# A change to a kernel

A Trainium2 kernel in Tile. Each change is traced through the code before it is run; then its result is given, and at the end why.

## The inputs

From the reference program:

~~~python
D_MODEL = 2048
BATCH = 1
SEQ = 256
DEPTH = 2
GRID_W = 64
CTX_LEN = 256
N_MIXERS = 3
EXPAND = 2
D_BRANCH = EXPAND * D_MODEL
FNET_GROUPS = 16
FNET_GROUP_DIM = D_BRANCH // FNET_GROUPS
ATTN_HEAD_DIM = 64
ATTN_Q_HEADS = D_BRANCH // ATTN_HEAD_DIM
ATTN_KV_HEADS = 8
ATTN_GROUP = ATTN_Q_HEADS // ATTN_KV_HEADS
WINDOW = 128
ATTN_BLOCK = 128
ROPE_BASE = 10000.0
GMLP_CHUNK = 128
GMLP_GROUPS = 16
GMLP_GROUP_DIM = D_BRANCH // GMLP_GROUPS
EPS = 1e-6
NEG_INF = -1e30
kernel_name = 'hybrid_fnet_swa_gmlp_prefix_dit'
_drawn_inputs = setup_inputs
def setup_inputs(seed: int = 0) -> dict:
    key = jax.random.key(seed)
    ks = jax.random.split(key, 18)
    n_of = [len(range(m, DEPTH, N_MIXERS)) for m in range(N_MIXERS)]
    kvw2 = 2 * ATTN_KV_HEADS * ATTN_HEAD_DIM
    def nrm(k, shape, s):
        return jax.random.normal(k, shape, jnp.float32) * s
    return {
        'x': nrm(ks[0], (BATCH, SEQ, D_MODEL), 1.0),
        'c': nrm(ks[1], (BATCH, D_MODEL), 1.0),
        'ctx': nrm(ks[2], (BATCH, CTX_LEN, D_MODEL), 1.0),
        'c_ctx': nrm(ks[3], (D_MODEL,), 1.0),
        'norm_g': 1.0 + nrm(ks[4], (DEPTH, D_MODEL), 0.02),
        'ada_w': nrm(ks[5], (DEPTH, D_MODEL, 3 * D_MODEL), 0.5 * D_MODEL ** -0.5),
        'ada_b': nrm(ks[6], (DEPTH, 3 * D_MODEL), 0.02),
        'w_out': nrm(ks[7], (DEPTH, D_BRANCH, D_MODEL), D_BRANCH ** -0.5),
        'fnet_w_in': nrm(ks[8], (n_of[0], D_MODEL, 2 * D_BRANCH), D_MODEL ** -0.5),
        'fnet_w_mix': nrm(ks[9], (n_of[0], FNET_GROUPS, FNET_GROUP_DIM, FNET_GROUP_DIM), FNET_GROUP_DIM ** -0.5),
        'attn_w_in': nrm(ks[10], (n_of[1], D_MODEL, 2 * D_BRANCH + kvw2), D_MODEL ** -0.5),
        'attn_sink': nrm(ks[11], (n_of[1], ATTN_Q_HEADS), 0.5),
        'gmlp_w_in': nrm(ks[12], (n_of[2], D_MODEL, 3 * D_BRANCH), D_MODEL ** -0.5),
        'gmlp_w_s': nrm(ks[13], (n_of[2], GMLP_GROUPS, GMLP_CHUNK, GMLP_CHUNK), GMLP_CHUNK ** -0.5),
        'gmlp_b_s': 1.0 + nrm(ks[14], (n_of[2], GMLP_GROUPS, GMLP_CHUNK), 0.02),
        'gmlp_ln_g': 1.0 + nrm(ks[15], (n_of[2], D_BRANCH), 0.02),
        'gmlp_ln_b': nrm(ks[16], (n_of[2], D_BRANCH), 0.02),
        'final_g': 1.0 + nrm(ks[17], (D_MODEL,), 0.02),
    }
def setup_inputs(seed=0):
    import zlib
    import numpy as np
    out = dict(_drawn_inputs(seed))
    spreads = {}
    factors = {'ctx': 4.084, 'norm_g': 8.0, 'ada_b': 4.499, 'attn_sink': 8.0, 'final_g': 2.823}
    for name, (base, spread) in spreads.items():
        noise = np.random.default_rng([zlib.crc32(name.encode()), seed]).standard_normal(out[name].shape)
        drawn = base * np.exp(spread * noise) if base else spread * noise
        out[name] = __import__('jax').numpy.asarray(drawn.astype(out[name].dtype))
    for name, factor in factors.items():
        out[name] = (out[name] * factor).astype(out[name].dtype)
    return out
~~~

## The kernel

This version passes the check below. Parts that the changes do not touch are left out, as marked.

~~~python
from contextlib import ExitStack, contextmanager, nullcontext
import numpy as np
import concourse.bass as bass
import concourse.tile as tile
from concourse import mybir
from concourse._compat import with_exitstack
from concourse.masks import make_identity
F32 = mybir.dt.float32
F32R = mybir.dt.float32r
F16 = mybir.dt.float16
AF = mybir.ActivationFunctionType
ALU = mybir.AluOpType
AX = mybir.AxisListType
P = 128
D = 2048
KT = D // P
DB = 4096
NB = DB // P
N = 256
G = 16
GD = 256
EPS = 1e-6
PS = 32768.0
I32 = mybir.dt.int32
@with_exitstack
def tile_dit(ctx: ExitStack, tc: tile.TileContext, a: dict, out: bass.AP):
    nc = tc.nc
    V, S, PE, GP = nc.vector, nc.scalar, nc.tensor, nc.gpsimd
    const = ctx.enter_context(tc.tile_pool(name="const", bufs=1))
    rawp = ctx.enter_context(tc.tile_pool(name="raw", bufs=3))
    wsp = ctx.enter_context(tc.tile_pool(name="ws", bufs=6))
    actp = ctx.enter_context(tc.tile_pool(name="act", bufs=33))
    pp = ctx.enter_context(tc.tile_pool(name="ps", bufs=8, space=bass.MemoryType.PSUM))
    dram = ctx.enter_context(tc.tile_pool(name="dram", bufs=1, space=bass.MemoryType.DRAM))
    def psum():
        return pp.tile([P, 512], F32, tag="ps", name="ps")
    def raw(src, q=None):
        t = rawp.tile([P, D], F32, tag="raw", name="raw")
        n = src.shape[-1]
        last_dma[0] = (q or nc.sync).dma_start(t[:, :n], src).ins
        return t
    last_dma = [None]
    def act(dt=F32):
        return actp.tile([P, 512], dt, tag="act", name="act")
    def cload(name, shape, q=None, pool=const):
        t = pool.tile(shape, F32, tag=name, name=name)
        (q or nc.gpsimd).dma_start(t, a[name])
        return t
    last_cast, last_sub = [None], [None]
    def split(h, l, src):
        last_cast[0] = S.copy(h, src).ins
        last_sub[0] = V.tensor_tensor(l, src, h.bitcast(F32), op=ALU.subtract).ins
    def half_split(t, i):
        h = wsp.tile([P, 1024], F32R, tag="ws", name="wh")
        l = wsp.tile([P, 1024], F32R, tag="ws", name="wl")
        split(h, l, t[:, i * 1024 : (i + 1) * 1024])
        return h, l
    def ws_split(t):
        return [half_split(t, i) for i in range(2)]
    def mm3(o, wh, wl, xh, xl, start, stop):
        PE.matmul(o, wh, xh, start=start, stop=False)
        PE.matmul(o, wh, xl, start=False, stop=False)
        return PE.matmul(o, wl, xh, start=False, stop=stop).ins
    def rsqrt(pool, src, w, tag, ahead=None, high=None):
        v = pool.tile([P, w], F32, tag=tag + "v", name=tag + "v")
        t = pool.tile([P, w], F32, tag=tag + "s", name=tag + "s")
        r = pool.tile([P, w], F32, tag=tag + "r", name=tag + "r")
        if ahead is None:
            V.tensor_scalar(v, src, 1.0 / D, EPS, op0=ALU.mult, op1=ALU.add)
        else:
            V.tensor_scalar(v, ahead, 1.0 / D, EPS, op0=ALU.mult, op1=ALU.add)
            V.scalar_tensor_tensor(v, src, 1.0 / D, v, op0=ALU.mult, op1=ALU.add).ins
        pow_end[0] = GP.tensor_tensor(r, v, mhalf[:, 0:w], op=ALU.pow).ins
        V.tensor_tensor(t, r, r, op=ALU.mult)
        V.scalar_tensor_tensor(t, t, -0.5, v, op0=ALU.mult, op1=ALU.mult)
        if high is not None:
            V.scalar_tensor_tensor(high, t, 1.5, r, op0=ALU.add, op1=ALU.mult)
        V.scalar_tensor_tensor(r, t, 1.5, r, op0=ALU.add, op1=ALU.mult)
        return r
    ident = const.tile([P, P], F32, name="ident")
    make_identity(nc, ident)
    ones = const.tile([P, 1], F32, name="ones")
    GP.memset(ones, 1.0)
    mhalf, pow_end = const.tile([P, 4], F32, name="mhalf"), [None]
    GP.memset(mhalf, -0.5)
    def bcast_rows(r4, dst):
        o = psum()
        for t in range(4):
            PE.matmul(o[:, t * P : (t + 1) * P], r4[:, t : t + 1].broadcast_to([P, P]), ident, start=True, stop=True)
        S.copy(dst, o)
    gs0 = const.tile([P, KT, 2], F32, name="gs0")
    sh0 = const.tile([P, KT, 2], F32, name="sh0")
    gt0 = const.tile([P, KT, 2], F32, name="gt0")
    gs1 = const.tile([P, KT, 2], F32, name="gs1")
    sh1 = const.tile([P, KT, 2], F32, name="sh1")
    gt1 = const.tile([P, KT, 1], F32, name="gt1")
    cc = cload("cc", [P, KT, 2], nc.sync)
    adab = cload("adab", [P, 2, 3, KT, 2], nc.scalar)
    ng = cload("ng", [P, 2, KT, 2], nc.scalar)
    S.activation(cc, cc, AF.Silu)
    fold_end = [None]
    def load_uh(g, kh, ld=raw, *until):
        return ld(a["wu"][g, kh], *until)[:, : 8 * 2 * 127].rearrange("p (k s c) -> p k s c", k=8, s=2)
    def fold_uh(v, g, kh):
        m = wsp.tile([P, 8, 127], F32, tag="ws", name="wm")
        fold_end[0] = V.tensor_tensor(m, v[:, :, 0, :], v[:, :, 1, :], op=ALU.subtract).ins
        if g < 2:
            t = wsp.tile([P, 8, 127], F32, tag="ws", name="wp")
            V.tensor_tensor(t, v[:, :, 0, :], v[:, :, 1, :], op=ALU.add)
            return t, m
        if kh == 0 and g > 2:
            V.tensor_tensor(v[:, :, 0, :], v[:, :, 0, :], v[:, :, 1, :], op=ALU.add)
        else:
            b = a["wu"][g, kh].rearrange("p (k s c) -> p k s c", k=8, s=2)[:, :, 1, :]
            nc.gpsimd.dma_start(out=v[:, :, 0, :], in_=b, accum_op=ALU.add)
        return v[:, :, 0, :], m
    def split_part(nm, t):
        l = wfp.tile([P, 8, 127], F32R, tag="wf", name=f"w{nm}l")
        h = wfp.tile([P, 8, 127], F32R, tag="wf", name=f"w{nm}h")
        split(h, l, t)
        return h, l
    def split_uh(v, m):
        return {"m": split_part("m", m), "p": split_part("p", v)}
    lay0 = ctx.enter_context(ExitStack())
    adap = lay0.enter_context(tc.tile_pool(name="ada", bufs=1))
    r_bc = adap.tile([P, 512], F32, name="r_bc")
    c32 = adap.tile([P, KT, 32], F32, name="c32")
    GP.memset(c32, 0.0)
    V.tensor_copy(c32[:, :, 0:2], cc)
    hx = []
# ... lines 131 to 133 left out
    sx = sta.enter_context(tc.tile_pool(name="sx", reuse_waits="tile", bufs=1))
    with tc.tile_pool(name="st", reuse_waits="tile", bufs=1, side="right") as st:
        xn = [sx.tile([P, D], F32, name=f"xn{t}") for t in range(4)]
        for t in range(4):
            nc.sync.dma_start(xn[t], a["x2"][t * P : (t + 1) * P, :])
        ss = st.tile([P, 4], F32, name="ss")
        rr = st.tile([P, 4], F32, name="rr")
        f0 = st.tile([P, KT, 2], F32, name="f0")
        sh16 = st.tile([P, KT, 2], F32, name="sh16")
        dump = st.tile([P, D], F32, tag="raw2", name="dump", bufs=2)
        sxd = std.enter_context(tc.tile_pool(name="sxd", reuse_waits="tile", bufs=1, side="right"))
        dm = sxd.tile([P, 2, N], F32, name="dm")
        nc.scalar.dma_start(dm, a["dmat"])
        dh = sxd.tile([P, 4, N], F32R, name="dh")
        dl = sxd.tile([P, 4, N], F32R, name="dl")
        for t in range(4):
# ... lines 150 to 152 left out
            V.tensor_scalar(dh[:, t], dm[:, t % 2], rr[:, t : t + 1], None, op0=ALU.mult)
            V.scalar_tensor_tensor(dl[:, t], dm[:, t % 2], rr[:, t : t + 1], dh[:, t].bitcast(F32), op0=ALU.mult, op1=ALU.subtract)
        ring = [["raw", -1] for _ in range(3)] + [["raw2", -1], ["raw2", 0]] + [["raw3", -1] for _ in range(2)]
        def raw_st(src, until, slots=7, kind=None):
            slot = min([r for r in ring[:slots] if kind in (None, r[0])], key=lambda r: r[1])
            slot[1] = until
            if slot[0] == "raw":
                return raw(src)
            t = (st if slot[0] == "raw2" else sxd).tile([P, D], F32, tag=slot[0], name=slot[0], bufs=2)
            nc.sync.dma_start(t[:, : src.shape[-1]], src)
            return t
        pe_end = [None]
        @contextmanager
        def pe_next():
            with tc.issue_after(pe_end[0]) if pe_end[0] else nullcontext():
                yield
        oa = [None]
        rows_end = [None]
        f0_end = [None]
        def ada_tile(i):
            nb, which, kg = i // 8, 1 - i // 4 % 2, i % 4
            t = raw_st(a["awp"][which, nb, kg], i / 2)
            if kg == 0:
                oa[0] = psum()
            for j in range(4):
                with pe_next():
                    r = PE.matmul(oa[0][j * 32 : (j + 1) * 32, :], c32[:, kg * 4 + j, :], t[:, j * 512 : (j + 1) * 512], start=kg == 0, stop=kg == 3)
            pe_end[0] = r.ins
        def ada_rows():
            rows = st.tile([P, 512], F32, tag="rows", name="rows")
            rows_end[0] = S.copy(rows, oa[0]).ins
            return rows
        def ada_fin(nb, which, rows):
            o2 = psum()
            with pe_next():
                for j in range(4):
                    r = PE.transpose(o2[:, j * P : (j + 1) * P], rows[:, j * P : (j + 1) * P], ident)
            pe_end[0] = r.ins
            kq = slice(nb * 4, nb * 4 + 4)
            dst = (sh0, gs0)[which][:, kq, :]
            V.tensor_reduce(dst, o2.rearrange("p (a j s) -> p a s j", a=4, j=4)[:, :, 0:2, :], axis=AX.X, op=ALU.add)
            V.tensor_tensor(dst, dst, adab[:, 0, which, kq], op=ALU.add)
            if which:
                V.scalar_tensor_tensor(dst, dst, 1.0, ng[:, 0, kq], op0=ALU.add, op1=ALU.mult)
        def fix_f0(nb):
            kq = slice(nb * 4, nb * 4 + 4)
            V.tensor_scalar(sh16[:, kq], sh0[:, kq], 16.0, None, op0=ALU.mult)
            V.tensor_tensor(f0[:, kq], f0[:, kq], gs0[:, kq], op=ALU.mult)
            V.tensor_tensor(f0[:, kq], f0[:, kq], sh16[:, kq], op=ALU.add)
            for k in range(nb * 4, nb * 4 + 4):
                h, l = hx[k]
                V.tensor_copy(h[:, :, 0], f0[:, k, :])
                f0_end[0] = V.tensor_tensor(l[:, :, 0], f0[:, k, :], h[:, :, 0].bitcast(F32), op=ALU.subtract).ins
        xs, od = {}, {}
        def x_split(nb, ss_=(0, 1)):
            for s in ss_:
                hl = [wsp.tile([P, 1024], F32R, tag="ws", name=n_) for n_ in ("xh", "xl")]
                for t in range(2):
                    h, l = (w[:, t * 512 : (t + 1) * 512] for w in hl)
                    x = xn[s * 2 + t][:, nb * 512 : (nb + 1) * 512]
                    if nb:
                        split(h, l, x)
                    else:
                        V.tensor_copy(h, x)
                        V.tensor_tensor(l, x, h.bitcast(F32), op=ALU.subtract)
                    xs[nb, s * 2 + t] = (h, l)
        def dft_unit(k, ss_=(0, 1)):
            nb, j = k // 4, k % 4
            if k not in od:
                od[k] = psum()
            q = slice(j * P, (j + 1) * P)
            for s, tt in [(s, tt) for s in ss_ for tt in range(2)]:
                t = s * 2 + tt
                h, l = xs[nb, t]
                with pe_next():
                    r = mm3(od[k][:, s * N : (s + 1) * N], h[:, q], l[:, q], dh[:, t, :], dl[:, t, :], tt == 0, tt == 1)
            pe_end[0] = r
        def evac_dft(k):
            o = od.pop(k)
            r = act()
            S.copy(r, o)
            V.tensor_copy(f0[:, k, :], o[:, 0::N])
            hx.append(r)
        scale_end, scale_act = [None], [None]
        def scale_hx(k):
            r = hx[k]
            h, l = act(F32R), act(F32R)
            for s in range(2):
                q = slice(s * N, (s + 1) * N)
                scale_act[0] = S.activation(h[:, q], r[:, q], AF.Copy, scale=gs0[:, k, s : s + 1]).ins
                scale_end[0] = V.scalar_tensor_tensor(l[:, q], r[:, q], gs0[:, k, s : s + 1], h[:, q].bitcast(F32), op0=ALU.mult, op1=ALU.subtract).ins
            hx[k] = (h.rearrange("p (s j) -> p s j", s=2), l.rearrange("p (s j) -> p s j", s=2))
        ou = [{}, {}, {}]
# ... lines 246 to 261 left out
        def sp_step(k):
            if k == 0:
                ou[0]["s"] = psum()[0:32, 0:260].rearrange("p (s j) -> p s j", s=2)
            h, l = hx[k]
            q = slice(k * 32, (k + 1) * 32)
            return mm3(ou[0]["s"], sph[:, q], spl[:, q], h[:, :, 0:130], l[:, :, 0:130], k == 0, k == KT - 1)
# ... lines 268 to 274 left out
        def fill_pe(n):
            for _ in range(n):
                g, nm, k = fill.pop(0)
                with pe_next():
                    r = sp_step(k) if nm == "s" else u_step(g, nm, k)
            pe_end[0] = r
# ... lines 281 to 283 left out
        def opening_step(p):
# ... lines 285 to 293 left out
            if p < 2:
                for k in range(4):
                    dft_unit(k, (p,))
                    if p:
                        evac_dft(k)
            elif us_:
                for k in us_:
                    dft_unit(k, (0,))
            elif fl[0]:
                fill_pe(fl[0])
            if p in (3, 4):
# ... lines 305 to 316 left out
            if us_:
                for k in us_:
                    dft_unit(k, (1,))
                    evac_dft(k)
            elif p > 6 and fl[1]:
                fill_pe(fl[1])
            for k in range(8):
# ... lines 324 to 332 left out
        wfp = us.enter_context(tc.tile_pool(name="wfp", reuse_waits="tile", bufs=8))
# ... lines 334 to 344 left out
        ua = us.enter_context(tc.tile_pool(name="ua", reuse_waits="tile", bufs=2))
        m_end = [None] * 3
        def load_m(g):
            m = ua.tile([P, 2, GD], F32, tag="m", name="m", bufs=1)
            nc.scalar.dma_start(m, a["wm"][g])
            mt = wsp.tile([P, 2, GD], F32, tag="ws", name="mt")
            lr = ua.tile([P, 2, GD], F32R, tag="ml", name="ml")
            mh = ua.tile([P, 2, GD], F32R, tag="mh", name="mh")
            V.tensor_tensor(mt[:, 0], m[:, 0], m[:, 1], op=ALU.add)
            V.tensor_tensor(mt[:, 1], m[:, 0], m[:, 1], op=ALU.subtract)
            split(mh, lr, mt)
            m_end[2] = last_sub[0]
            o = psum()
            mm3(o[:, 0:GD], ch[:, 0, :], cl[:, 0, :], mh[:, 0, :], lr[:, 0, :], True, False)
# ... lines 359 to 364 left out
            pqh = ua.tile([P, 512], F32R, tag="pqh", name="pqh")
            pql = ua.tile([P, 512], F32R, tag="pql", name="pql")
            split(pqh, pql, o)
            sp = ua.tile([96, GD], F32R, tag="sp", name="sp")
            m_end[0] = S.activation(sp, o2[0:96, 0:GD], AF.Copy, scale=mk[:, g : g + 1]).ins
            m_end[1] = V.scalar_tensor_tensor(sp[64:96, :], o2[64:96, 0:GD], mk[64:96, g : g + 1], sp[64:96, :].bitcast(F32), op0=ALU.mult, op1=ALU.subtract).ins
            return pqh, pql, sp
        cst = ua.tile([P, 4, P], F32, name="cst", bufs=1)
        nc.scalar.dma_start(cst, a["cst"])
        ch = ua.tile([P, 4, P], F32R, name="ch", bufs=1)
        cl = ua.tile([P, 4, P], F32R, name="cl", bufs=1)
        mk = cload("mk", [96, G], nc.scalar, adap)
        wsr = wsp.tile([P, 512], F32, tag="ws", name="wsr")
# ... lines 378 to 384 left out
        fill_pe(4)
        with tc.issue_after(last_sub[0]):
            raws[0, 1] = fold_uh(raws[0, 1], 0, 1)
        ada_tile(17)
        fill_pe(4)
        split(ch, cl, cst)
        spw = wsp.tile([P, 1024], F32R, tag="ws", name="spw")
        sph, spl = spw[:, 0:512], spw[:, 512:1024]
        split(sph, spl, wsr)
        ada_tile(18)
        fill_pe(4)
# ... lines 396 to 424 left out
        def split_ws(nm, t):
            l = wsp.tile([P, 8, 127], F32R, tag="ws", name=f"w{nm}l")
            h = wsp.tile([P, 8, 127], F32R, tag="ws", name=f"w{nm}h")
            split(h, l, t)
            return h, l
        def fold_2(kh, nm):
            v = v2[kh]
            if nm == "p":
                V.tensor_tensor(v[:, :, 0, :], v[:, :, 0, :], v[:, :, 1, :], op=ALU.add)
                return
            m = wsp.tile([P, 8, 127], F32, tag="ws", name="wm")
            fold_end[0] = V.tensor_tensor(m, v[:, :, 0, :], v[:, :, 1, :], op=ALU.subtract).ins
            return m
        ada_tile(24)
# ... lines 439 to 454 left out
        for k in range(12, KT):
            with tc.issue_after(last_sub[0]):
                scale_hx(k)
        ada_tile(28)
# ... lines 459 to 464 left out
        wu[2][1]["m"] = split_ws("m", m2)
        with tc.issue_after(last_sub[0]):
            fold_2(1, "p")
        fill_pe(6)
# ... lines 469 to 478 left out
    fd = [dram.tile([P, 512], F32, name=f"fd{b}") for b in range(NB)]
    up = us.enter_context(tc.tile_pool(name="up", reuse_waits="tile", bufs=2))
# ... lines 481 to 483 left out
    def after_evac(g):
        with tc.issue_after(evacs[g][0]), tc.issue_after(evacs[g][1]):
            yield
    asp = up.tile([96, 2, 130], F32R, name="asp", bufs=1)
    for g in range(G):
        if g == 2:
            mix0 = ft_end[0]
        if g == 3:
# ... lines 492 to 496 left out
            mix1 = ft_end[0]
        elif g == 4:
            w = []
            for kh in range(2):
                with tc.issue_after((mix0, mix1)[kh]):
                    v, m = fold_uh(load_uh(g, kh), g, kh)
                    w.append({"m": split_part("m", m)})
                    if kh == 0:
                        w[0]["p"] = split_part("p", v)
        elif g > 4:
            with tc.issue_after(evacs[g - 2][1]):
                f3 = [fold_uh(load_uh(g, kh), g, kh) for kh in range(2)]
# ... lines 509 to 512 left out
        if g == 0:
            am = []
            for i in range(2):
                mh = up.tile([P, 2, P], F32R, name=f"mh{i}", bufs=1)
                ml = up.tile([P, 2, P], F32R, name=f"ml{i}", bufs=1)
# ... lines 518 to 520 left out
        if g == 1:
            pqh, pql, sp = m1
        elif g > 2:
            pqh, pql, sp = load_m(g)
        if g > 4:
# ... lines 526 to 532 left out
        def part(xs, ks=range(KT)):
            for nm, c0, c1 in xs:
                if nm not in oa:
                    oa[nm] = psum()[0:127, 0 : 2 * (c1 - c0)].rearrange("p (s j) -> p s j", s=2)
            for k in ks:
                for nm, c0, c1 in xs:
                    wh, wl = w[k // 8][nm]
                    h, l = hx[k]
                    r = mm3(oa[nm], wh[:, k % 8, :], wl[:, k % 8, :], h[:, :, c0:c1], l[:, :, c0:c1], k == 0, k == KT - 1)
            return r
        if g == 2:
            with tc.issue_after(f0_end[0]), tc.issue_after(pe_end[0]):
                pqh, pql, sp = load_m(g)
        elif 2 < g < G - 1:
            part(parts[:1])
        elif g == G - 1:
            part(parts, range(2))
            mix()
            part(parts, range(2, KT))
        if g == 0:
            ov = ou[0]["s"]
            S.copy(asp[0:32], ov)
            asp_end = [S.copy(asp[64:96], ov).ins]
            pqh, pql, sp = m0
            asp_end.append(V.tensor_tensor(asp[32:64], ov, asp[0:32].bitcast(F32), op=ALU.subtract).ins)
        mh, ml = am[g % 2]
        split(mh[0:127, :, 1:128], ml[0:127, :, 1:128], oa["m"][:, :, 1:128])
        if 0 < g < G - 1:
            mix()
        if 2 < g < G - 1:
            part(parts[1:])
        ph = up.tile([127, 2, 130], F32R, tag="aph", name="aph")
        pl = up.tile([127, 2, 130], F32R, tag="apl", name="apl")
        split(ph, pl, oa["p"])
        evacs.append((last_cast[0], last_sub[0]))
        def mix(g=g, mh=mh, ml=ml, ph=ph, pl=pl, pqh=pqh, pql=pql, sp=sp):
            for db in range(2):
# ... lines 570 to 578 left out
                gsb = up.tile([P, 2, P], F32, tag="gsb", name="gsb")
                S.copy(gsb, gv)
                ft = up.tile([P, 2, N], F32, tag="ft", name="ft")
                V.tensor_tensor(ft[:, :, 0:128], gcv[:, :, 0:128], gsb, op=ALU.subtract)
                ft_end[0] = V.tensor_tensor(ft[:, :, 129:256], gcv[:, :, 1:128], gsb[:, :, 1:128], op=ALU.add).ins
                if g == G - 3:
                    ft_end[1] = ft_end[0]
                ft_end[2] = S.copy(ft[:, :, 128:129], gcv[:, :, 128:129]).ins
                (nc.gpsimd if 0 < g < G - 2 else nc.scalar).dma_start(fd[g * 2 + db], ft.rearrange("p s j -> p (s j)"))
        if g == G - 1:
            mix()
    us.close()
    def ada_done(i):
        layer, which, dst = ((0, 2, gt0), (1, 1, gs1), (1, 0, sh1), (1, 2, gt1))[i]
        ns = dst.shape[-1]
        V.tensor_tensor(acc[:, i, 0:2, :, 0:ns], acc[:, i, 0:2, :, 0:ns], acc[:, i, 2:4, :, 0:ns], op=ALU.add)
        V.tensor_tensor(dst, acc[:, i, 0, :, 0:ns], acc[:, i, 1, :, 0:ns], op=ALU.add)
        V.tensor_tensor(dst, dst, adab[:, layer, which, :, 0:ns], op=ALU.add)
        if (layer, which) == (1, 1):
            V.scalar_tensor_tensor(dst, dst, 1.0, ng[:, 1], op0=ALU.add, op1=ALU.mult)
    def ada_jobs():
        for pieces in ((0,), (1, 2, 3)):
            for kh in range(2):
                cb = adap.tile([P, 2, 1024], F32, tag="cb", name="cb")
# ... lines 603 to 606 left out
                for i in pieces:
                    for fg in range(8):
# ... lines 609 to 614 left out
                        if kh == 1 and fg == 7:
                            ada_done(i)
                        yield
        while True:
            yield
    ada = ada_jobs()
    adat = lay0.enter_context(tc.tile_pool(name="adat", bufs=1))
    junk = adat.tile([P, 512], F32, name="junk")
    acc = adat.tile([P, 4, 4, KT, 2], F32, name="acc")
    with tc.tile_pool(name="yp", reuse_waits="tile", bufs=32) as ypool:
        ys = []
        for b in range(NB):
            y = ypool.tile([P, 512], F32, tag="y", name="y")
# ... lines 628 to 630 left out
        def make_hs(k):
            xt = act()
            hs_end[2] = nc.gpsimd.dma_start(xt, a["xT"][:, k, :]).ins
            h, l = act(F32R), act(F32R)
            for s in range(2):
                q = slice(s * N, (s + 1) * N)
                t = xt[:, q]
                with tc.issue_after(ft_end[1]):
                    V.scalar_tensor_tensor(t, t, gs0[:, k, s : s + 1], r_bc[:, q], op0=ALU.mult, op1=ALU.mult)
                hs_end[1] = S.activation(h[:, q], t, AF.Identity, bias=sh0[:, k, s : s + 1]).ins
                hs_end[0] = V.scalar_tensor_tensor(l[:, q], t, sh0[:, k, s : s + 1], h[:, q].bitcast(F32), op0=ALU.add, op1=ALU.subtract).ins
            hs.append((h, l))
        with tc.tile_pool(name="zp", reuse_waits="tile", bufs=2) as zp:
            def z_out(b, o):
                y = ys[b]
                z = zp.tile([P, 512], F32, tag="z", name="z")
                S.activation(z, o, AF.Silu)
                V.tensor_tensor(y, y, z, op=ALU.mult)
                if b >= 4:
                    with tc.issue_after(hs_end[0]) if b < 8 else nullcontext():
                        for _ in range(2 if b in (10, 17, 24) else 1):
                            next(ada)
# ... lines 653 to 684 left out
        def y_split0(i):
            for j in range(2):
                h, l = act(F32R), act(F32R)
                split(h, l, ys[i % 16 * 2 + j])
                yy[i, j] = (h, l)
        def evac0(k, o):
            t = xin.pop(0)
            t2 = act()
            for s in range(2):
                q = slice(s * N, (s + 1) * N)
                V.scalar_tensor_tensor(t[:, q], o[:, q], gt0[:, k, s : s + 1], t[:, q], op0=ALU.mult, op1=ALU.add)
                if k >= 14:
                    sq_end[0] = S.activation(t2[:, q], t[:, q], AF.Square).ins
            x1.append(t)
            if k < 14:
# ... lines 700 to 704 left out
        def row_sums(i):
            for t in range(4):
                st_end[0] = PE.matmul(sums[i // 2][:, (i % 2 * 4 + t) * 64 : (i % 2 * 4 + t + 1) * 64], sqs[i][:, t * P : (t + 1) * P], ones.broadcast_to([P, 64]), start=True, stop=True).ins
        xin, sq_end, st_end, sums = [], [None], [None], []
        identr = act(F32R)[:, 0:P]
# ... lines 710 to 742 left out
    x1d = dram.tile([2, P, D], F32, name="x1d")
    gated = dram.tile([1, D], F32, name="gated")
    def x1_turn(tb, c):
        o = psum()
        for j in range(4):
            PE.transpose(o[:, j * P : (j + 1) * P], x1[c * 4 + j][:, tb * P : (tb + 1) * P], ident)
        t = act()
        S.copy(t, o)
        nc.sync.dma_start(x1d[tb, :, c * 512 : (c + 1) * 512], t)
# ... lines 752 to 754 left out
    ssum = [const.tile([P, 4], F32, name=f"ssum{i}") for i in range(2)]
    for d, b in zip(ssum, sums):
        V.tensor_reduce(d, b.rearrange("p (i t c) -> p t i c", i=2, t=4)[:, :, :, 0], axis=AX.X, op=ALU.add)
    r4h = const.tile([P, 4], F32R, name="r4h")
    r4l = const.tile([P, 4], F32R, name="r4l")
    r4 = rsqrt(const, ssum[1], 4, "q", ssum[0], r4h)
    V.tensor_tensor(r4l, r4, r4h.bitcast(F32), op=ALU.subtract)
    r_bc1 = act()
    with tc.issue_after(st_end[0]):
        o = psum()
        PE.transpose(o[0:KT, 0:P], gt1.rearrange("p k s -> p (k s)"), ident)
        gr = const.tile([KT, P], F32, name="gr")
# ... lines 767 to 772 left out
    for t in range(4):
        for i, rp in enumerate((r4h, r4l)):
            bc_end = PE.matmul(r_ps[t // 2][:, t % 2 * P : (t % 2 + 1) * P], rp[:, t : t + 1].broadcast_to([P, P]), identr, start=i == 0 and t % 2 == 0, stop=i == 1 and t % 2 == 1).ins
    with tc.issue_after(bc_end):
        x1_turn(1, 2)
    lay0.close()
    l1c = ctx.enter_context(tc.tile_pool(name="l1c", reuse_waits="tile", bufs=1))
# ... lines 780 to 782 left out
    nsink = l1c.tile([P, 64], F32, name="nsink")
    V.tensor_scalar(nsink, sink, -1.0, None, op0=ALU.mult)
    V.tensor_scalar(sink, sink, -float(np.log(PS)), None, op0=ALU.add)
    def roped(dst, src, tb, pool, tag="rt", eng=V):
        t2 = pool.tile([P, 512], F32, tag=tag, name="rt")
        sv = src.rearrange("p (h d) -> p h d", d=64)
        eng.tensor_tensor(dst.rearrange("p (h d) -> p h d", d=64), sv, rope[:, 0, tb, :].unsqueeze(1).broadcast_to([P, 8, 64]), op=ALU.mult)
        s4 = src.rearrange("p (h a t i) -> p h a t i", a=2, t=2, i=16)
        t4 = t2.rearrange("p (h a t i) -> p h a t i", a=2, t=2, i=16)
        sn = rope[:, 1, tb, :].rearrange("p (a t i) -> p a t i", a=2, t=2)
        for t in range(2):
            eng.tensor_tensor(t4[:, :, :, t, :], s4[:, :, :, 1 - t, :], sn[:, :, t, :].unsqueeze(1).broadcast_to([P, 8, 2, 16]), op=ALU.mult)
        eng.tensor_tensor(dst, dst, t2, op=ALU.add)
    with tc.tile_pool(name="h1", reuse_waits="tile", bufs=16) as h1p:
        hx1 = []
        v01, vs = [], []
        dsc = h1p.tile([P, 8], F32, name="dsc", bufs=1)
        kT = []
        with tc.tile_pool(name="kvp", reuse_waits="tile", bufs=2) as kvp:
            hc1 = []
            oner = kvp.tile([P, P], F32R, name="oner", bufs=1)
            S.activation(oner, ident, AF.Identity, bias=1.0, scale=0.0)
            for k in range(KT):
                hx = h1p.tile([P, 512], F32R, tag="h1", name="h1")
                hc = kvp.tile([P, 512], F32R, tag="h1c", name="h1c", bufs=16)
                t = kvp.tile([P, 512], F32, tag="ht", name="ht")
                for s, h in ((0, hx), (1, hc)):
                    q = slice(s * N, (s + 1) * N)
                    V.scalar_tensor_tensor(t[:, q], x1[k][:, q], gs1[:, k, s : s + 1], r_bc1[:, q] if k else r_ps[s], op0=ALU.mult, op1=ALU.mult)
                    a_ = S.activation(h[:, 0:N], t[:, q], AF.Identity, bias=sh1[:, k, s : s + 1]).ins
                    if s == 0:
                        a_end = a_
                    e = V.scalar_tensor_tensor(h[:, N : 2 * N], t[:, q], sh1[:, k, s : s + 1], h[:, 0:N].bitcast(F32), op0=ALU.add, op1=ALU.subtract).ins
                if k == 0:
                    h_end = [e] + [S.copy(r_bc1[:, i * N : (i + 1) * N], r_ps[i]) for i in range(2)]
                    with tc.issue_after(bc_end), tc.issue_after(a_end):
                        x1_turn(0, 3)
                        x1_turn(1, 3)
                hx1.append(hx)
                hc1.append(hc)
            o = [[psum() for _ in range(2)] for _ in range(4)]
            for kg in range(8):
                with tc.issue_after(h_end[0]), tc.issue_after(sq_end[0]):
                    w = ws_split(raw(a["wkv"][kg])) if kg else [w0, half_split(wr, 1)]
                for j in range(2):
                    k = kg * 2 + j
                    wh, wl = w[j]
                    for tb in range(4):
                        h = (hx1, hc1)[tb // 2][k]
                        c = (tb % 2) * P
                        for kv in range(2):
                            q = slice(kv * 512, (kv + 1) * 512)
                            mm3(o[tb][kv], h[:, c : c + P], h[:, N + c : N + c + P], wh[:, q], wl[:, q], k == 0, k == KT - 1)
            kr = []
            for tb in range(4):
                t, ab = act(), act(F32R)
                S.copy(t, o[tb][1])
                S.activation(ab, o[tb][1], AF.Abs)
                vs.append((t, ab))
                t = act()
                if tb < 2:
                    roped(t, o[tb][0], tb, actp, "act")
                else:
                    S.copy(t, o[tb][0])
                kr.append(t)
            l1 = psum()
            for tb in range(4):
                PE.matmul(l1, oner, vs[tb][1], start=tb == 0, stop=tb == 3)
            l1s, up_, ex = act(), act(), act(I32)
            V.tensor_scalar(l1s, l1, 2.0**-96, None, op0=ALU.max)
            V.tensor_scalar(ex, l1s.bitcast(I32), 23, None, op0=ALU.logical_shift_right)
            V.tensor_scalar(up_.bitcast(I32), ex, -1.0, 268.0, op0=ALU.mult, op1=ALU.add)
            V.tensor_scalar(up_.bitcast(I32), up_.bitcast(I32), 23, None, op0=ALU.logical_shift_left)
            V.tensor_scalar(ex, ex, -30.0, None, op0=ALU.add)
            dn = [actp.tile([P, 4, 2, 64], F32, tag="act", name="dn") for _ in range(2)]
            for i in range(2):
                V.tensor_scalar(dn[i].bitcast(I32), ex[:, i * N : (i + 1) * N].rearrange("p (h d) -> p h d", d=64).unsqueeze(2).broadcast_to([P, 4, 2, 64]), 23, None, op0=ALU.logical_shift_left)
            for tb in range(4):
                t = vs[tb][0]
                va = actp.tile([P, 8, P], F16, tag="act", name="v")
                tv = t.rearrange("p (h d) -> p h d", d=64)
                V.tensor_tensor(t, t, up_, op=ALU.mult)
                S.copy(va[:, :, 0:64], tv)
                GP.tensor_tensor(va[:, :, 64:128], tv, va[:, :, 0:64], op=ALU.subtract)
                v01.append(va)
        y1 = []
        raw1, fin = [None], []
        oA, kg1, yh = [], [0], []
        with tc.tile_pool(name="at", reuse_waits="tile", bufs=2) as at:
            kk, qq, obs, szs = {}, {}, {}, {}
            defer = []
            def w1_next():
                n = kg1[0]
                kg1[0] += 1
                if n % 2 == 0:
                    raw1[0] = raw(a["wo1a"][n // 2])
                return half_split(raw1[0], n % 2)
            def y_split(k):
                if 16 <= k < 24:
                    t = act(F32R)
                else:
                    t = (h1p if k < 16 else fin[0]).tile([P, 512], F32R, tag="h1" if k < 16 else "ys", name="ys", bufs=16)
                split(t[:, 0:N], t[:, N : 2 * N], y1[k // 2][:, (k % 2) * N : (k % 2 + 1) * N])
                yh.append(t)
            def o1_step(k, os_, wh, wl):
                while len(yh) <= min(k + 4, NB - 1) and (len(yh) < 24 or fin):
                    y_split(len(yh))
                for tb in range(2):
                    mm3(os_[tb], yh[k][:, tb * P : (tb + 1) * P], yh[k][:, N + tb * P : N + (tb + 1) * P], wh, wl, k == 0, k == NB - 1)
            slot = [0]
            def k_turn(hp):
                o = psum()
                for tb in range(4):
                    PE.transpose(o[:, tb * P : (tb + 1) * P], kr[tb][:, hp * P : (hp + 1) * P], ident)
                t = act()
                S.copy(t, o)
                kT.append(t)
            def d_turn(half):
                o = psum()
                for j in range(4):
                    PE.transpose(o[:, j * P : (j + 1) * P], dn[half][:, j].rearrange("p c d -> p (c d)"), ident)
                V.tensor_copy(dsc[:, half * 4 : half * 4 + 4], o[:, 0::P])
            def prep_kk(hk):
                kkh = at.tile([P, 512], F32R, tag="kkh", name="kkh")
                kkl = at.tile([P, 512], F32R, tag="kkl", name="kkl")
                b = (hk % 2) * 64
                src = kT[hk // 2][b : b + 64, :]
                for c in (0, 64):
                    S.copy(kkh[c : c + 64, :], src)
                for c in (0, 64):
                    GP.tensor_tensor(kkl[c : c + 64, :], src, kkh[b : b + 64, :].bitcast(F32), op=ALU.subtract)
                kk[hk] = (kkh, kkl)
            def finish_q(hk, oq):
                qr = []
                for tb in range(2):
                    t = act()
                    if hk == 0:
                        roped(t, oq[tb], tb, actp, "act")
                    else:
                        t0 = act()
                        S.copy(t0, oq[tb])
                        roped(t, t0, tb, actp, "act", GP)
                    qr.append(t)
                if hk:
                    prep_kk(hk)
                for p2 in range(2):
                    defer.append((slot[0], lambda p2=p2: q_turn(hk, p2, qr)))
            def q_turn(hk, p2, qr):
                o = psum()
                for pr in range(2):
                    for tb in range(2):
                        c = (p2 * 2 + pr) * P
                        PE.transpose(o[:, (pr * 2 + tb) * P : (pr * 2 + tb + 1) * P], qr[tb][:, c : c + P], ident)
                qa = at.tile([P, 512], F32R, tag="qa", name="qa", bufs=3)
                qb = at.tile([P, 512], F32R, tag="qb", name="qb", bufs=3)
                S.copy(qa[0:64, :], o[0:64, :])
                S.copy(qb[64:128, :], o[64:128, :])
                V.tensor_tensor(qa[64:128, :], o[0:64, :], qa[0:64, :].bitcast(F32), op=ALU.subtract)
                V.tensor_tensor(qb[0:64, :], o[64:128, :], qb[64:128, :].bitcast(F32), op=ALU.subtract)
                qq[hk, p2] = (qa, qb)
            def units():
                order = [("q", 0)]
                for hk in range(8):
                    if hk < 7:
                        order.append(("q", hk + 1))
                    order += [("z", b) for b in range(hk * 4, hk * 4 + 4)]
                for kind, n in order:
                    if kind == "q":
                        oq = []
                        for kg in range(4):
                            for i in range(2):
                                yield kind, n, kg * 2 + i, oq
                    else:
                        oz = []
                        for i in range(2):
                            yield kind, n, i, oz
                for k in range(12):
                    yield "o", k, 0, None
            ulist = list(units())
            raws1 = {}
            pos = [0]
            def prep(u):
                kind, n, i, _ = u
                if kind == "o":
                    return w1_next()
                src = (kind, n, i // 2)
                if src not in raws1:
                    raws1[src] = raw(a["wq"][n, i // 2] if kind == "q" else a["wz1"][n])
                return half_split(raws1[src], i % 2)
            ready = {}
            def emit_unit():
                if pos[0] >= len(ulist):
                    return
                u = ulist[pos[0]]
                if pos[0] not in ready:
                    ready[pos[0]] = prep(u)
                if pos[0] + 1 < len(ulist):
                    ready[pos[0] + 1] = prep(ulist[pos[0] + 1])
                w = ready.pop(pos[0])
                pos[0] += 1
                kind, n, i, o = u
                if kind == "o":
                    if n == 0:
                        oA.extend([psum(), psum()])
                    for j in range(2):
                        o1_step(n * 2 + j, oA, *(t[:, j * 512 : (j + 1) * 512] for t in w))
                    return
                wh, wl = w
                if kind == "q":
                    if i == 0:
                        o += [psum(), psum()]
                    if (n, i) == (0, 4):
                        with tc.issue_after(last_cast[0]):
                            prep_kk(0)
                    for j in range(2):
                        k = i * 2 + j
                        q = slice(j * 512, (j + 1) * 512)
                        for tb in range(2):
                            mm3(o[tb], hx1[k][:, tb * P : (tb + 1) * P], hx1[k][:, N + tb * P : N + (tb + 1) * P], wh[:, q], wl[:, q], k == 0, k == KT - 1)
                    if i == 7:
                        finish_q(n, o)
                else:
                    if i == 0:
                        o.append(psum())
                    for k in range(i * 8, i * 8 + 8):
                        q = slice((k % 8) * P, (k % 8 + 1) * P)
                        for part in (0, 1) if k < KT - 1 else (1, 0):
                            if part == 0:
                                PE.matmul(o[0], wh[:, q], hx1[k], start=k == 0, stop=k == KT - 1)
                            else:
                                PE.matmul(o[0][:, 0:N], wl[:, q], hx1[k][:, 0:N], start=False, stop=False)
                    if i == 1:
                        th = at.tile([P, N], F32, tag="th", name="th", bufs=3)
                        zs = at.tile([P, N], F32, tag="zs", name="zs", bufs=1)
                        S.copy(zs, o[0][:, N : 2 * N])
                        V.tensor_tensor(zs, o[0][:, 0:N], zs, op=ALU.add)
                        S.activation(th, zs, AF.Tanh, scale=0.5)
                        V.scalar_tensor_tensor(th, th, 1.0, zs, op0=ALU.add, op1=ALU.mult)
                        szs[n] = th
                        emit_y(n)
            ydone = set()
            def emit_y(blk):
                if blk not in szs or (blk, 1) not in obs or blk in ydone:
                    return
                ydone.add(blk)
                if blk % 2 == 0:
                    y1.append(act())
                V.scalar_tensor_tensor(y1[blk // 2][:, (blk % 2) * N : (blk % 2 + 1) * N], obs[blk, 1], dsc[:, blk // 4 : blk // 4 + 1], szs.pop(blk), op0=ALU.mult, op1=ALU.mult)
            def stage_s(i):
                hk, blk, hh = i // 8, i // 2, i % 2
                p2, pr = (blk % 4) // 2, blk % 2
                kkh, kkl = kk[hk]
                q2 = qq[hk, p2][hh]
                pt = [at.tile([P, 512], F32, tag="p", name="p", bufs=3) for _ in range(2)]
                mx = at.tile([P, 2], F32, tag="mx", name="mx")
                sm = at.tile([P, 2], F32, tag="sm", name="sm")
                es = at.tile([P, 2], F32, tag="es", name="es")
# ... lines 1040 to 1052 left out
                ft = at.tile([P, 8, 2, P], F16, tag="ft", name="ft", bufs=3)
                for tb in range(2):
                    f = at.tile([P, 1024], F16, tag="f", name="f", bufs=3)
                    S.activation(f[:, 0:512], pt[tb], AF.Copy, scale=sm[:, tb : tb + 1])
                    V.scalar_tensor_tensor(f[:, 512:1024], pt[tb], sm[:, tb : tb + 1], f[:, 0:512], op0=ALU.mult, op1=ALU.subtract)
                    nc.sync.dma_start_transpose(ft[:, :, tb, :], f)
                return ft
            def stage_o(i, ft):
                hk, blk, hh = i // 8, i // 2, i % 2
                oo = psum()
                for kb in range(4):
                    fh, fl = (ft[:, j, :, :].rearrange("p t q -> p (t q)") for j in (kb, 4 + kb))
                    PE.matmul(oo[:, 0:N], v01[kb][:, hk, :], fh, start=kb == 0, stop=False)
                    PE.matmul(oo[:, 0:N], v01[kb][:, hk, :], fl, start=False, stop=kb == 3)
                if hh == 0:
                    obs[blk, 0] = at.tile([P, N], F32, tag="ob", name="ob", bufs=4)
                ob = obs[blk, 0]
                t = at.tile([64, N], F32, tag="ot", name="ot", bufs=1)
# ... lines 1071 to 1086 left out
            def filler():
                j = slot[0]
                slot[0] += 1
                emit_unit()
                if defer and defer[0][0] + 2 < j:
                    defer.pop(0)[1]()
# ... lines 1093 to 1103 left out
        with tc.tile_pool(name="fin", reuse_waits="tile", bufs=1) as fp:
            fin.append(fp)
            gbc = fp.tile([P, D], F32, name="gbc")
# ... lines 1107 to 1112 left out
            fg = fp.tile([P, D], F32, name="fg")
            nc.gpsimd.dma_start(fg, a["fg"].broadcast_to([P, D]))
            ss = fp.tile([P, 9], F32, name="ss")
            sum_end = [None]
            def evac(tb, cb, o, c0=0, c1=512, col=None, square=True):
                col = tb * 4 + cb if col is None else col
                q, qx = slice(cb * 512 + c0, cb * 512 + c1), slice(c0, c1)
                t, x = act()[:, 0 : c1 - c0], x2[tb][cb][:, qx]
                V.tensor_tensor(t, o[:, qx], gbc[:, q], op=ALU.mult)
                sum_end[0] = V.tensor_tensor(x, x, t, op=ALU.add).ins
                if square:
                    S.activation(t, x, AF.Square, accum_out=ss[:, col : col + 1])
                if cb < 3:
                    GP.tensor_tensor(x, x, fg[:, q], op=ALU.mult)
            for k in range(24, NB, 2):
                w = w1_next()
# ... lines 1129 to 1146 left out
            def step(k, tb, wh, wl, q=slice(0, 512), first=0, last=NB - 1):
                mm3(o[tb][:, q], yh[k][:, tb * P : (tb + 1) * P], yh[k][:, N + tb * P : N + (tb + 1) * P], wh[:, q], wl[:, q], k == first, k == last)
            def finish(tb):
                s2, v, t2, r = (fp.tile([P, 1], F32, tag=n_, name=n_, bufs=2) for n_ in ("s2", "fv", "ft", "fr"))
# ... lines 1151 to 1154 left out
                last = ss[:, tb * 4 + n : tb * 4 + n + 1]
                GP.tensor_tensor(v, last, s2, op=ALU.add)
                GP.tensor_tensor(r, v, mhalf[:, 0:1], op=ALU.pow)
                V.tensor_tensor(t2, r, r, op=ALU.mult)
                V.scalar_tensor_tensor(t2, t2, -0.5 * D**0.5, v, op0=ALU.mult, op1=ALU.mult)
                V.scalar_tensor_tensor(r, t2, 1.5 * D**0.5, r, op0=ALU.add, op1=ALU.mult)
                wide = rawp.tile([P, D], F32, tag="raw", name="wide")
                for c, c0, c1 in ((2, 0, 256), (0, 0, 512), (2, 256, 512), (3, 0, 512), (1, 0, 512)):
                    t = x2[tb][c][:, c0:c1]
                    q = slice(c * 512 + c0, c * 512 + c1)
                    if c == 3:
                        V.scalar_tensor_tensor(wide[:, q], t, r, fg[:, q], op0=ALU.mult, op1=ALU.mult)
                        q = slice(1280, D)
                        t = wide[:, q]
                    elif c == 2:
                        o_ = wide[:, q] if c0 else t
                        V.tensor_scalar(o_, t, r, None, op0=ALU.mult)
# ... lines 1172 to 1177 left out
            for kg in range(8):
# ... lines 1179 to 1181 left out
                else:
                    w = []
                    for i in range(2):
                        if kg * 2 + i < 13:
                            for j in range(2):
                                h, l = act(F32R), act(F32R)
                                split(h, l, t[:, (i * 2 + j) * 512 : (i * 2 + j + 1) * 512])
                                w.append((h, l))
                        else:
# ... lines 1191 to 1210 left out
def _perm():
    j = np.arange(N)
    return np.where(j <= 128, j, 384 - j)
# ... lines 1214 to 1287 left out
_OUT = (N, D)
def kernel(**inputs):
    import concourse.bacc as bacc
    from concourse.bass_utils import run_bass_kernel_spmd
    inputs = {k: np.asarray(v) for k, v in inputs.items()}
    arrays = _layout(inputs)
    nc = bacc.Bacc("TRN2", target_bir_lowering=False, num_devices=1)
    aps = {k: nc.dram_tensor(f"in_{k}", v.shape, F32, kind="ExternalInput").ap() for k, v in arrays.items()}
    out = nc.dram_tensor("out_0", _OUT, F32, kind="ExternalOutput").ap()
    with tile.TileContext(nc, schedule_with_timeline_sim=True) as tc:
        tile_dit(tc, aps, out)
    r = run_bass_kernel_spmd(nc, [{f"in_{k}": v for k, v in arrays.items()}], core_ids=[0])
    return r.results[0]["out_0"][np.argsort(_perm())][None]
~~~

## The check

Each version is built for the chip and then run in the instruction-level simulator with its race detector on. The run must end, and the outputs must be finite and agree with the reference within bounds. A version can fail by a data race, a semaphore race, a deadlock, NaN or inf, wrong values, a read of memory that it has not written, or a refusal by the build. The simulator fills memory that was never written with NaN and refuses most reads of bytes that still belong to an earlier tile. Tile gives a tile its slot at its first write; tiles of one tag take their slots in the order in which the code first writes them, while other ready work may be reordered; a deadlock over slots is found when the kernel is built. The race detector takes semaphore waits and drains, with what follows from them, as order. Queue order serves between TensorE's matmuls and transposes, except in the row-tile case below; on another engine it does not order a compute instruction's write after an earlier compute instruction's read, whatever the distance. It also counts as data races, when nothing orders them, two engines on one PSUM bank and 32-partition quadrant, reads included; two matmuls from different row tiles of one tiling mode into one bank and quadrant; and two Pool instructions in which different Q7 cores both read or both write the same 16 partitions, the cores being counted from each operand's start partition. A wait on an engine's compute instruction covers its earlier compute instructions. Most reads of SBUF or PSUM bytes last written under another tensor's name are refused, padding included.

## Change 1, to the kernel above

~~~diff
--- before.py
+++ after.py
@@ -945,19 +945,22 @@
                 for hk in range(8):
                     if hk < 7:
                         order.append(("q", hk + 1))
-                    order += [("z", b) for b in range(hk * 4, hk * 4 + 4)]
+                    for b in range(hk * 4, hk * 4 + 4):
+                        order.append(("z", b))
+                        if b >= 24:
+                            order += [("o", n) for n in range((b - 24) * 3 // 2, (b - 23) * 3 // 2)]
                 for kind, n in order:
                     if kind == "q":
                         oq = []
                         for kg in range(4):
                             for i in range(2):
                                 yield kind, n, kg * 2 + i, oq
+                    elif kind == "o":
+                        yield kind, n, 0, None
                     else:
                         oz = []
                         for i in range(2):
                             yield kind, n, i, oz
-                for k in range(12):
-                    yield "o", k, 0, None
             ulist = list(units())
             raws1 = {}
             pos = [0]
~~~

### Trace

1. The diff has three places, all inside `units()`. The first expands the z list: after each `("z", b)` with b >= 24, entries `("o", n)` are inserted. The second adds an `"o"` branch yielding `kind, n, 0, None`. The third removes the trailing loop that yielded o0 to o11 after every z. No tile, tag or shape changes; only the order in which units write tags "ws", "raw", "ps", "h1", "act", "th" and "zs" moves.

2. Index count. `range((b - 24) * 3 // 2, (b - 23) * 3 // 2)` gives b=24: o0; b=25: o1, o2; b=26: o3; b=27: o4, o5; b=28: o6; b=29: o7, o8; b=30: o9; b=31: o10, o11. All twelve appear once and in order, so `w1_next`, with its counter `kg1`, loads the same halves of `wo1a` as before. The unit total stays 64 q + 64 z + 12 o = 140, so the unseen filler calls find the same count. The tuple shape matches `kind, n, i, o = u`. This closes.

3. Positions. The q units and z0 to z23 fill 0 to 111; z24 takes 112 and 113, o0 is 114, z25 is 115 and 116, o1 and o2 are 117 and 118. A middle trip: z28 is 126 and 127, o6 is 128. The last: z31 is 136 and 137, o10 and o11 are 138 and 139. Formerly z31 ended at 127 and o0 was 128. Thus o0 now precedes the units z25 to z31.

4. Are the y values o0 needs present in code order? `o1_step(0, ...)` runs `while len(yh) <= min(k + 4, NB - 1)`, so `y_split(0)` to `y_split(4)` are called, then `y_split(5)` for k=1, unless already made elsewhere. These read blocks 0 to 5 in `y1`, whose z units lie far earlier. o11 reaches only `y_split(23)`, since `len(yh) < 24 or fin` stops it while `fin` is empty. The loop pairing fillers with `stage_o` is partly left out, so the exact slot of each `obs` is not on the page; no failure is shown here.

5. Where do those y halves live? For k < 16, `y_split` takes `(h1p if k < 16 else fin[0]).tile([P, 512], F32R, tag="h1" ..., bufs=16)`. Tag "h1" of pool `h1p` has 16 slots. The KT=16 loop filled every one: `hx = h1p.tile([P, 512], F32R, tag="h1", name="h1")`, kept in `hx1`. `dsc` has its own tag. So ys for k=0 is the seventeenth tile of the tag, and its first write must follow the release of some `hx1` tile.

6. When is an `hx1` tile released? After all its accessors. Every z unit reads them: `PE.matmul(o[0], wh[:, q], hx1[k], ...)` and `PE.matmul(o[0][:, 0:N], wl[:, q], hx1[k][:, 0:N], ...)`. Unit i=0 covers k=0 to 7, unit i=1 covers k=8 to 15, so each of the 16 tiles is read by every z up to z31. The last readers of `hx1[0]` to `hx1[7]` are at 136, and of `hx1[8]` to `hx1[15]` at 137. Before the change, all these readers stood ahead of 128; now o0 at 114 needs a slot they hold.

7. Could the scheduler move z25 to z31 ahead of o0 to free the slots? At o0, `oA.extend([psum(), psum()])` makes two tiles of tag "ps", first written by `mm3(os_[tb], yh[k]...)` with k=0. Those matmuls read `yh[0]`. Unit z25 then takes `o.append(psum())`, also tag "ps". First writes of one tag follow code order, so z25's bank cannot be written until both `oA` tiles are. The cycle is: `oA` first write waits on `yh[0]`; `yh[0]` waits on an "h1" slot; the slot waits on z31's matmuls; those wait on psum tiles behind `oA`. An earlier `y_split(0)` call in a left-out line would not help, since the slot release still requires z31. A free bank does not break the order.

8. Other resources. `oA` holds 2 of 8 banks for longer, which leaves six. "th" with three slots sees later z units, so pressure falls. The partition and dtype patterns of o and z are unchanged, with no new race visible.

9. Ranking: the index and value checks close, and the "h1" slot cycle is certain on every schedule. It depends on printed lines only: 16 `hx1` tiles, 16 slots, z25 to z31 reading them after o0, and the order of first writes on tag "ps" from step 7. The forecast is a deadlock over slots, found when the kernel is built, before any data is computed.

Verdict before the run: it deadlocks (chance of passing: 3 in 100).

### Result

The version deadlocked.

~~~text
DeadlockException: Deadlock detected!
Tile ys_14757 (needed by I-14758, InstTensorCopy from kernel.py::51) is waiting for a slot of tag 'h1' of pool 'h1' (bufs=16); all of that tag's slots are held by h1_9257, h1_9284, h1_9293, h1_9302, h1_9311, h1_9320, h1_9329, h1_9338, h1_9347, h1_9356, h1_9365, h1_9374, h1_9383, h1_9392, h1_9401, h1_9410.
Tile wh_14859 (needed by I-14861, InstTensorCopy from kernel.py::51) is waiting for a slot of tag 'ws' of pool 'ws' (bufs=6); all of that tag's slots are held by wh_14694, wh_14751, wh_14800, wl_14695, wl_14752, wl_14801.
Tile raw_15085 (needed by I-15086, InstDMACopy from kernel.py::40) is waiting for a slot of tag 'raw' (without tag= or offset=, a tile's tag is its name) of pool 'raw' (bufs=3); all of that tag's slots are held by raw_14692, raw_14909, raw_14960.
If the tiles on a line above must be live at the same time, raise bufs= for their tag or give some of them another tag.
  line 1300, in kernel: with tile.TileContext(nc, schedule_with_timeline_sim=True) as tc:
~~~

## Trying a fix

Steps 5 to 7 found it: `ys_14757` is the seventeenth "h1" tile, behind the 16 held `hx1` tiles `h1_9257` to `h1_9410`. A repair must give every y half read before z31 another home, without more lasting "act" tiles than the eight already spent.

~~~diff
--- before.py
+++ after.py
@@ -879,12 +879,12 @@
                 return half_split(raw1[0], n % 2)
             def y_split(k):
-                if 16 <= k < 24:
+                if k < 8:
                     t = act(F32R)
                 else:
-                    t = (h1p if k < 16 else fin[0]).tile([P, 512], F32R, tag="h1" if k < 16 else "ys", name="ys", bufs=16)
+                    t = (h1p if k < 24 else fin[0]).tile([P, 512], F32R, tag="h1" if k < 24 else "ys", name="ys", bufs=16)
                 split(t[:, 0:N], t[:, N : 2 * N], y1[k // 2][:, (k % 2) * N : (k % 2 + 1) * N])
                 yh.append(t)
             def o1_step(k, os_, wh, wl):
-                while len(yh) <= min(k + 4, NB - 1) and (len(yh) < 24 or fin):
+                while len(yh) <= min(k + 4, NB - 1 if k >= 8 else 7) and (len(yh) < 24 or fin):
                     y_split(len(yh))
                 for tb in range(2):
@@ -949,5 +949,6 @@
                         order.append(("z", b))
                         if b >= 24:
-                            order += [("o", n) for n in range((b - 24) * 3 // 2, (b - 23) * 3 // 2)]
+                            order += [("o", n) for n in range((b - 23) // 2, (b - 22) // 2)]
+                order += [("o", n) for n in range(4, 12)]
                 for kind, n in order:
                     if kind == "q":
~~~

o0 to o3 follow z24, z26, z28 and z30 and read only y halves 0 to 7, now in "act". Halves 8 to 23 fill the 16 "h1" slots, first requested by o4 after z31. The count stays 140. Printed "act" holders peak near 24 (12 `y1`, 8 `ys`, 4 `v01`) plus temporaries, under 33. Left-out code in the last phase that counts on the old release order is the main risk; PSUM pressure is the other. Chance of passing: 77 in 100.

The patched version passed the check.

The run confirms that the slot cycle is gone; the patched version was not run on a chip. The patch cures the fault but gives up part of the change: of the ten o units that the change put ahead of z31, only o0 to o3 stay there, and `y_split` looks no further than half 7 before o4. The halves still read before z31 move to "act"; halves 8 to 23 stay in "h1" or take its slots because o4 to o11 are deferred. The limit of eight lasting "act" tiles rests on left-out lines.

## Why change 1 failed

The rule that decides the case comes in part from the check's description of slots: a tile takes its slot at its first write, tiles of one tag in code order; to this step 6 adds that the slot is free only after all its accessors. The message confirms the wait on 'h1' but names no "ps" tile. Before the change every o unit stood after z31, so the last readers of `hx1` preceded the first `ys`.

On a chip. The build stops while the instructions are being ordered, so no program exists and nothing reaches a chip.

The trace in hindsight. Steps 5 to 7 decided it, and the patched version bears them out: it takes an "h1" slot for `ys` only after z31 in the code, and it passes. The "ps" link of step 7 is drawn from the order rule and remains likely rather than shown; it fits the held 'ws' pairs. The trace left out the 'ws' and 'raw' waits that the message adds. Step 4 rightly drew no failure from left-out filler lines. The patched run still reads y halves 0 to 7 among the last z units and passes, which settles its doubt about `obs` for those halves only.

To carry over. When units are reordered across others in Tile, check for each tag that a moved unit writes whether its new tile needs a slot whose last reader now comes later in the code, and whether those readers in turn wait for the moved unit, for example through the order of first writes on another tag. Both together make the deadlock.
